# A change to a kernel

A Trainium2 kernel in raw Bass. Each change is traced through the code before it is run; then its result is given, and at the end why.

## The inputs

From the reference program:

~~~python
D_MODEL = 1024
BATCH = 1
SEQ = 128
DEPTH = 1
DEC_BATCH = 1
DEC_SEQ = 2048
PAST_LEN = 256
GRID_W = 64
MIX_POOL = D_MODEL // 2
POOL_WINDOWS = (2, 4, 8, 16)
N_POOL_GROUPS = len(POOL_WINDOWS)
POOL_GROUP_CH = MIX_POOL // N_POOL_GROUPS
SSD_INNER = D_MODEL - MIX_POOL
SSD_HEAD_DIM = 64
SSD_HEADS = SSD_INNER // SSD_HEAD_DIM
SSD_GROUPS = 2
SSD_STATE = 128
CONV_K = 5
CHUNK = 128
CONV_DIM = SSD_INNER + 2 * SSD_GROUPS * SSD_STATE
D_IN_PROJ = MIX_POOL + SSD_INNER + CONV_DIM + 2 * SSD_HEADS
N_EXPERTS = 16
EXPERT_FF = D_MODEL
CAPACITY_FACTOR = 2
N_MOD = 6
POS_BASE = 10000.0
EPS = 1e-6
kernel_name = 'hybrid_pool_ssd_ec_diffusion_step'
~~~

The reference program's inputs, by name, type and shape:

~~~text
x_prompt: float32 [1, 128, 1024]
x_sample: float32 [1, 2048, 1024]
state_ssm_fwd: float32 [1, 1, 8, 64, 128]
state_ssm_bwd: float32 [1, 1, 8, 64, 128]
c: float32 [1, 1024]
c_ctx: float32 [1024]
norm_mix_g: float32 [1, 1024]
w_ada: float32 [1, 1024, 6144]
b_ada: float32 [1, 6144]
w_in: float32 [1, 1024, 2064]
pool_w: float32 [1, 4, 128, 128]
pool_scale: float32 [1, 512]
conv_w: float32 [1, 5, 1024]
conv_b: float32 [1, 1024]
a_log_fwd: float32 [1, 8]
a_log_bwd: float32 [1, 8]
dt_bias_fwd: float32 [1, 8]
dt_bias_bwd: float32 [1, 8]
d_skip: float32 [1, 8]
ssm_norm_g: float32 [1, 512]
w_out: float32 [1, 1024, 1024]
norm_ffn_g: float32 [1, 1024]
w_router: float32 [1, 1024, 16]
w_gate: float32 [1, 16, 1024, 1024]
w_up: float32 [1, 16, 1024, 1024]
w_down: float32 [1, 16, 1024, 1024]
final_norm_g: float32 [1024]
~~~

## The kernel

This version passes the check below. Parts that the changes do not touch are left out, as marked.

~~~python
from contextlib import ExitStack
import numpy as np
import concourse.bass as bass
from concourse import mybir
F32 = mybir.dt.float32
F32R = mybir.dt.float32r
BF16 = mybir.dt.bfloat16
I32 = mybir.dt.int32
U32 = mybir.dt.uint32
ALU = mybir.AluOpType
ACT = mybir.ActivationFunctionType
AX_X = mybir.AxisListType.X
P = 128
D = 1024
KD = D // P
# ... lines 16 to 19 left out
MOD_T = 6 * KD
MIXC = 16
H, HD, NS = 8, 64, 128
HH = 2 * H
# ... lines 24 to 32 left out
C_LAT, C_CTX, G_MIX, G_FFN, G_FIN, G_SSM, S_POOL, B_CONV, W_CONV = 0, 8, 16, 24, 32, 40, 44, 48, 56
# ... lines 34 to 36 left out
SH_A, SC_A, G_A, SH_M, SC_M, G_M = (n * KD for n in range(6))
# ... lines 38 to 40 left out
def over_tiles(eng, count, tasks, lead=2):
    lag_most = max(lag for _, lag in tasks)
    lo = (lag_most + lead + 1) // 2 * 2
    hi = count // 2 * 2
    def step(t, b, j):
        for fn, lag in tasks:
            if isinstance(t, int) and not 0 <= t - lag < count:
# ... lines 48 to 50 left out
    if hi - lo < 4:
        lo = hi = count + lag_most
# ... lines 53 to 58 left out
    for t in range(hi, count + lag_most):
# ... lines 60 to 88 left out
class Kit:
# ... lines 90 to 94 left out
    def ps(self, name, shape, dt=F32):
# ... lines 96 to 99 left out
    def sems(self, name, n):
        return [self.sem(f"{name}{k}") for k in range(n)]
# ... lines 102 to 106 left out
    nc.clear_and_free_semaphores(Kit.used)
    nc.all_engine_barrier()
    Kit.used.clear()
# ... lines 110 to 115 stand in the diff
ROW_SLOT = (1, 0, 2, 3)
NSTART = 3
STRIP = 32
CHUNK_TILES = (3, 3, 3, 4, 4)
CHUNK_LAST = tuple(sum(CHUNK_TILES[:m + 1]) - 1 for m in range(5))
CHUNKS = [(P * (CHUNK_LAST[m] + 1 - n), P * n) for m, n in enumerate(CHUNK_TILES)]
NM = len(CHUNKS)
# ... lines 123 to 129 left out
STEADY = [("conv", t) for t in range(2, 8)] + [("pool", p) for p in POOLS] + [("z", n) for n in range(1, 4)]
NS_COL = len(STEADY)
# ... lines 132 to 144 left out
def early_group(m, q):
    return NM * 0 + 4 * m + q
def steady_group(j, m):
    return 4 * NM + NM * j + m
def bank_of(s):
    r = s - 4 * NM
    if 0 <= r < NM * Z_AT:
# ... lines 152 to 158 left out
def early_order():
    events, turned = [], NSTART
    for m in range(NM):
        while turned < NT and turned <= CHUNK_LAST[m] + (1 if m else 0):
            events.append(("turn", turned))
            turned += 1
        for q in range(4):
# ... lines 166 to 168 left out
            if m + 1 < NM and turned < NT and turned <= CHUNK_LAST[m + 1] + 1:
# ... lines 170 to 180 left out
def front(nc, g, io):
    with ExitStack() as ctx:
        k = Kit(nc, ctx, "front")
        bada, scond = k.sb("bada", [P, MOD_T]), k.sb("scond", [P, KD, STRIP])
        sel_dt = k.sb("sel_dt", [2 * HH, HH])
        stat = k.sb("stat", [P, 2, 4])
        sel = stat[:, :, 3]
# ... lines 188 to 198 stand in the diff
            whi.append(k.sb(f"whi{buf}", [P, KD, P], F32R))
            wraw.append(shared(f"wraw{buf}", [P, KD, P]))
            wlo.append(k.sb(f"wlo{buf}", [P, KD, P], F32R))
        dtraw = shared("dtraw", [P, KD, 2 * HH])
# ... lines 203 to 208 stand in the diff
            prow, pcol = ke.sb("prow", [P, 2, 512]), ke.sb("pcol", [P, 512])
            pack, packb = ke.sb("pack", [NCOL, P]), ke.sb("packb", [MOD_T, P])
            row, ones_row = ke.sb("row", [1, NROW]), ke.sb("ones_row", [1, P])
            wa_slots = ke.sb("wa", [P, NB_FIRST, KD, 512])
            mod_row = ke.sb("mod_row", [P, NB_FIRST, 512])
# ... lines 214 to 221 left out
        ht = shared("ht", [P, KD, T])
        hlo = k.sb("hlo", [P, KD, T], F32R)
        ps = k.ps("ps", [P, 8, 512])
# ... lines 225 to 231 stand in the diff
        def sems(*names):
            return [k.sem(n) for n in names]
        vectors_loaded, consts_made, ones_made, turned, cols_copied, cond_ready, sel_made = sems(
            "vectors_loaded", "consts_made", "ones_made", "turned", "cols_copied", "cond_ready", "sel_made")
        wa_loaded = k.sems("wa_loaded", NB_FIRST)
        block_done, block_copied, mod_turned, mod_chain = sems("block_done", "block_copied", "mod_turned", "mod_chain")
        x_loaded, pos_loaded, pcol_loaded = k.sems("x_loaded", 2), k.sems("pos_loaded", 2), k.sem("pcol_loaded")
        xs_stored = k.dma_sems("xs_stored", 2)
        row_added = k.sem("row_added")
        pos_added, ssq_done, std_done, rstd_done, xn_done, xt_done = sems(
            "pos_added", "ssq_done", "std_done", "rstd_done", "xn_done", "xt_done")
        ht_act, ht_dve, hi_done, lo_done = sems("ht_act", "ht_dve", "hi_done", "lo_done")
        dtw_loaded, w_loaded = k.sem("dtw_loaded"), k.sems("w_loaded", 3)
        whi_done, wlo_done = k.sems("whi_done", 4), k.sems("wlo_done", 4)
        macro_done, u_done, dt_turned, dt_copied = sems("macro_done", "u_done", "dt_turned", "dt_copied")
        z_stored = k.dma_sem("z_stored")
# ... lines 248 to 259 stand in the diff
        hb_stored = k.dma_sems("hb_stored", NB_H)
        g.back_stored = [(hb_stored[b], 16 * len(range(b, N_BACK + 1, NB_H))) for b in range(NB_H)]
        late_stored, z3_stored = k.dma_sem("late_stored"), k.dma_sem("z3_stored")
        w_in = io["w_in"][0].rearrange("(k p) n -> p k n", p=P)
        w_ada = io["w_ada"][0].rearrange("(k p) n -> p k n", p=P)
        mixed = io["mixed"]
        x_lat, x_ctx = io["x_sample"][0], io["x_prompt"][0]
        vecs = [
# ... lines 268 to 277 left out
            (row[:, 0:8], io["dt_bias_fwd"]), (row[:, 8:16], io["dt_bias_bwd"]),
            (row[:, 16:24], io["a_log_fwd"]), (row[:, 24:32], io["a_log_bwd"]),
# ... lines 280 to 286 stand in the diff
        def w_buffer(j):
            return j % 2
# ... lines 289 to 291 left out
        def _(sp):
# ... lines 293 to 328 left out
            sp.dma_start(dtraw[:, :, HH:2 * HH], w_in[:, :, 2048:2048 + HH]).then_inc(dtw_loaded, 16)
# ... lines 330 to 334 left out
            for i in range(4, NT):
                store_x(i - 2)
# ... lines 337 to 354 stand in the diff
                else:
                    sp.wait_ge(macro_done, steady_group(j - 1, 0))
# ... lines 357 to 360 left out
            def store_back(n):
                sp.dma_start(io["back"][n, :, :], hb[:, n % NB_H, :]).then_inc(hb_stored[n % NB_H], 16)
# ... lines 363 to 375 stand in the diff
            for n in range(NB_X):
                load_back(n)
            sp.wait_ge(st_copied, 1)
            store_back(0)
            for at in GAPS:
# ... lines 381 to 385 left out
                if at == (11, 0):
                    load_column(NS_COL - 1)
                if j == NS_COL - 1:
# ... lines 389 to 396 left out
        def _(pool):
            pool.memset(g.ident[:, :], 0.0).then_inc(ones_made, 1)
            pool.memset(g.ones[:, :], 1.0).then_inc(ones_made, 1)
            pool.memset(ones_row[:, :], 1.0).then_inc(ones_made, 1)
            pool.memset(g.eps[:, :], EPS).then_inc(ones_made, 1)
            pool.memset(scond[:, :, :], 0.0).then_inc(ones_made, 1)
# ... lines 403 to 405 left out
            pool.affine_select(out=g.tri_le[:, :], in_=g.ones[:, :], compare_op=ALU.is_ge, fill=0.0,
                               base=0, pattern=[[1, P]], channel_multiplier=-1).then_inc(consts_made, 1)
            pool.affine_select(out=g.tri_ge[:, :], in_=g.ones[:, :], compare_op=ALU.is_ge, fill=0.0,
# ... lines 409 to 429 left out
            def load_piece(x):
# ... lines 431 to 433 left out
                pool.dma_start(zst[:, 0:n], mixed[4, :, t0:t0 + n]).then_inc(z_back, 16)
            def store_piece(x):
# ... lines 436 to 442 stand in the diff
            store_piece(0)
            load_piece(1)
# ... lines 445 to 448 left out
            store("z", 2, 1, u, u_stored[1], (u_done, steady_group(Z_AT + 1, NM)))
# ... lines 450 to 455 left out
            g.mixed_stored = [(z_stored, 16 * (NM + 1)), (u_stored[0], 32), (z3_stored, 16 * (NM + 1)), (u_stored[1], 32),
                              (late_stored, 16 * NM)]
        @block.tensor
        def _(pe):
# ... lines 460 to 473 left out
            def group(s, m, buf):
# ... lines 475 to 479 left out
                if buf is None:
                    for kk in range(KD):
                        for q, h in enumerate((hhi, hlo)):
                            mm = pe.matmul(ps[0:2 * HH, out, 0:n], dtw[:, kk, :], h[:, kk, t0:t0 + n],
                                           start=(kk == 0 and q == 0), stop=(kk == KD - 1 and q == 1))
                else:
                    for kk in range(KD):
                        for q, (wt, h) in enumerate(((whi, hhi), (whi, hlo), (wlo, hhi))):
                            mm = pe.matmul(ps[:, out, 0:n], wt[buf][:, kk, :], h[:, kk, t0:t0 + n],
                                           start=(kk == 0 and q == 0), stop=(kk == KD - 1 and q == 2))
                mm.then_inc(macro_done, 1)
            def dt_turn(m):
                pe.wait_ge(sel_made, 2)
                pe.wait_ge(u_done, early_group(m, 0) + 1)
                for q in range(CHUNK_TILES[m]):
                    i = CHUNKS[m][0] // P + q
# ... lines 496 to 523 stand in the diff
            pe.transpose(ps_bada, packb[:, :], g.ident[0:MOD_T, 0:MOD_T]).then_inc(turned, 1)
            pe.matmul(ps_row, ones_row[:, :], row[:, :], start=True, stop=True).then_inc(turned, 1)
            def block_product(n):
                pe.wait_ge(wa_loaded[n], 16)
                for kk in range(KD):
                    strip = slice(STRIP * (kk % 4), STRIP * (kk % 4) + STRIP)
                    mm = pe.matmul(ps[strip, 4 + n, :], scond[:, kk, :], wa(n)[:, kk, :], start=(kk < 4), stop=(kk >= 4))
                mm.then_inc(block_done, 1)
# ... lines 532 to 540 left out
            keep_running(pe, g, ps[:, 7, 0:P], 24)
# ... lines 542 to 546 left out
            keep_running(pe, g, ps[:, 4, 0:P], 8)
            turn(2, 1)
            keep_running(pe, g, ps[:, 4, 0:P], 16)
            for what, *at in order:
                if what == "turn":
                    turn(at[0])
                elif what == "dt_turn":
# ... lines 554 to 563 left out
            def sums():
                pe.wait_ge(rate_chain, V_RATE)
                pe.matmul(ps_sums[0], g.tri_le[:, :], g.dec[:, :, 0:H], start=True, stop=True)
                pe.matmul(ps_sums[1], g.tri_ge[:, :], g.dec[:, :, H:HH], start=True, stop=True)
# ... lines 568 to 574 stand in the diff
            def turn_back(n):
                pe.wait_ge(xb_loaded[n % NB_X], 16 * (n // NB_X) + 16)
                if n >= 2:
                    pe.wait_ge(xw_done, n - 1)
                    pe.wait_ge(bt_done, n - 1)
                else:
                    pe.wait_ge(u_done, steady_group(Z_AT, 0))
                    pe.wait_ge(rate_act, A_DECAYS)
# ... lines 583 to 587 left out
            def back_state(n):
# ... lines 589 to 591 left out
                if n < 2:
                    pe.wait_ge(st_copied, 1)
                    pe.wait_ge(mod_added, NB - NB_FIRST)
                else:
                    pe.wait_ge(bh_done, n - 1)
                for a in range(2):
# ... lines 598 to 604 stand in the diff
                    group(steady_group(j, m), m, w_buffer(j))
                    if (j, m) == (3, 0):
                        sums()
                    if (j, m) == (10, 2):
                        turn_state()
                    for x in BACK_STATES.get((j, m), ()):
# ... lines 611 to 621 stand in the diff
                act.dma_start(wa(n), w_ada[:, :, 512 * n:512 * n + 512]).then_inc(wa_loaded[n], 16)
            act.wait_ge(turned, 3)
            act.activation(g.cols[:, :], ps_cols, ACT.Copy).then_inc(cols_copied, 1)
# ... lines 625 to 628 left out
            act.activation(scond[:, :, 0], g.cols[:, C_CTX:C_CTX + 8], ACT.Silu).then_inc(cond_ready, 1)
            act.activation(scond[:, :, 1], g.cols[:, C_LAT:C_LAT + 8], ACT.Silu).then_inc(cond_ready, 1)
# ... lines 631 to 643 left out
            def split_part(part, i):
# ... lines 645 to 649 left out
                for kk in range(4 * part, 4 * part + 2):
                    ins = act.activation(ht[:, kk, cols], ps_t[b][:, slot_in(i, kk), :], ACT.Identity,
                                         scale=g.scale_a[:, kk, v:v + 1], bias=g.mod[:, SH_A + kk, v:v + 1])
# ... lines 653 to 656 left out
            def split_x(i):
# ... lines 658 to 660 left out
                for kk in range(4):
                    ins = act.activation(ht[:, kk, cols], ps_t[b][:, kk, :], ACT.Identity,
                                         scale=g.scale_a[:, kk, v:v + 1], bias=g.mod[:, SH_A + kk, v:v + 1])
# ... lines 664 to 670 left out
            def copy_out(s, m, dst_u, func=ACT.Copy):
                act.wait_ge(macro_done, s + 1)
                for po, pn, uo in pieces(*CHUNKS[m]):
                    ins = act.activation(dst_u[:, uo:uo + pn], ps[:, bank_of(s), po:po + pn], func)
                ins.then_inc(u_done, 1)
            def early_out(m, q):
                s, n = early_group(m, q), CHUNKS[m][1]
                if q == 0:
                    if m:
                        act.wait_ge(z_stored, 16 * (m + 1))
                    act.wait_ge(macro_done, s + 1)
                    act.activation(zst[0:2 * HH, 0:n], ps[0:2 * HH, bank_of(s), 0:n], ACT.Copy).then_inc(u_done, 1)
                elif q == 3:
                    act.wait_ge(dt_turned, m + 1)
                    act.wait_ge(macro_done, s + 1)
                    act.activation(zst[:, 0:n], ps[:, bank_of(s), 0:n], ACT.Copy).then_inc(u_done, 1)
                    act.wait_ge(u_done, s + 1)
                    t0, at = CHUNKS[m][0], 0
                    for n1 in ((CTX, n - CTX) if m == 0 else (n,)):
                        act.dma_start(mixed[4, :, t0 + at:t0 + at + n1], zst[:, at:at + n1]).then_inc(z_stored, 16)
# ... lines 691 to 695 left out
            def block_out(n):
                act.wait_ge(block_done, BLOCKS.index(n) + 1)
                act.activation(mod_row[:, ROW_SLOT[n], :], ps[:, 4 + n, :], ACT.Copy).then_inc(block_copied, 1)
# ... lines 699 to 711 left out
            act.activation(dtw[:, :, 0:HH], dtraw[:, :, HH:2 * HH], ACT.Copy).then_inc(whi_done[3], 1)
# ... lines 713 to 718 left out
            for what, *at in order:
# ... lines 720 to 729 left out
                elif what == "product":
                    waiting.append(at)
            for group in waiting:
                if group == [NM - 1, 3]:
                    split_w(0, 2)
                early_out(*group)
            act.wait_ge(dt_turned, NM)
            act.activation(g.dt_raw[:, :, :].rearrange("p i h -> p (i h)"), ps_dt, ACT.Copy).then_inc(dt_copied, 1)
# ... lines 738 to 752 stand in the diff
                act.activation(g.dec[:, :, :], g.dec[:, :, :], ACT.Exp, scale=-1.0).then_inc(rate_act, 1)
            def rate_log():
                act.wait_ge(rate_chain, V_RATE)
                act.activation(g.nacum[:, :, :], g.dt_raw[:, :, :], ACT.Ln).then_inc(rate_act, 1)
            def rate_decays():
                act.wait_ge(rate_chain, V_SUMS)
                act.activation(g.wend[:, :, :], g.wend[:, :, :], ACT.Exp).then_inc(rate_act, 1)
                act.activation(g.dec[:, :, :], ps_tot, ACT.Exp).then_inc(rate_act, 1)
# ... lines 761 to 770 left out
            def z_piece(x):
                n = CHUNKS[x][1]
                act.wait_ge(z_back, 16 * x + 16)
                act.activation(zst[:, 0:n], zst[:, 0:n], ACT.Silu).then_inc(z_silu, 1)
            for j, (kind, n) in enumerate(STEADY):
                if j + 1 < NS_COL and j != LATE_W[0]:
# ... lines 777 to 783 left out
                elif j < POOL_AT + 2:
                    act.wait_ge(conv_done, j + 1)
                elif j < Z_AT + 2:
                    act.wait_ge(p_done, j - POOL_AT - 1)
                else:
# ... lines 789 to 796 stand in the diff
                        copy_b(x)
                    if (j, m) == LATE_W:
# ... lines 799 to 806 left out
                elif j == 1:
                    rate_log()
                elif j == 3:
                    rate_decays()
        @block.vector
        def _(dve):
            dve.wait_ge(consts_made, 1)
            dve.tensor_reduce(sel, g.ident[:, :].rearrange("p (s w) -> p w s", w=STRIP)[:, 0:2, :], AX_X, ALU.add
# ... lines 815 to 829 left out
            def modulate_part(part, i):
# ... lines 831 to 833 left out
                for kk in range(4 * part + 2, 4 * part + 4):
                    ins = dve.tensor_scalar(ht[:, kk, cols], ps_t[b][:, slot_in(i, kk), :], g.scale_a[:, kk, v:v + 1],
                                            g.mod[:, SH_A + kk, v:v + 1], ALU.mult, ALU.add)
# ... lines 837 to 842 left out
            def add_blocks(part):
                base = 4 * part
                dve.wait_ge(mod_turned, 2 * part + 2)
                for n in (part, 2 + part):
                    dve.tensor_tensor(g.mod[:, 4 * n:4 * n + 4, :], ps[:, 4 + n, 0:8].rearrange("p (m w) -> p m w", w=2),
# ... lines 848 to 851 left out
                dve.tensor_tensor(g.scale_a[:, kks, :], g.mod[:, SC_A + 4 * part:SC_A + 4 * part + 4, :], gains, ALU.mult
# ... lines 853 to 856 left out
            def modulate(i):
# ... lines 858 to 860 left out
                for kk in range(4, KD):
                    ins = dve.tensor_scalar(ht[:, kk, cols], ps_t[b][:, kk, :], g.scale_a[:, kk, v:v + 1],
                                            g.mod[:, SH_A + kk, v:v + 1], ALU.mult, ALU.add)
# ... lines 864 to 893 left out
            dve.tensor_tensor(dtw[:, :, HH:2 * HH], dtraw[:, :, HH:2 * HH], dtw[:, :, 0:HH].bitcast(F32),
# ... lines 895 to 912 left out
            def conv(t):
                b = t % 2
                chain.start(t)
                dve.wait_ge(u_done, early_group(NM - 1, 1 + t) + 1 if t < 2 else steady_group(t - 2, NM))
# ... lines 917 to 933 left out
            def pooling(x):
# ... lines 935 to 940 left out
                dve.wait_ge(u_done, steady_group(POOL_AT + x, NM))
# ... lines 942 to 948 left out
                while 2 * half < win:
# ... lines 950 to 959 left out
                for first, stride, e in ((U_CTX, U_LAT - U_CTX, 0), (U_CTX + CTX - 8, U_END - U_CTX - CTX, 8)):
                    inv = g.rows[:, R_EDGE + 16 * p + e:R_EDGE + 16 * p + e + 8]
                    for seq in range(2):
                        o = first + seq * stride
                        link(dve.tensor_tensor(out[:, o:o + 8], sums[:, o:o + 8], inv, ALU.mult))
# ... lines 965 to 974 stand in the diff
                ins.then_inc(rate_chain, 1)
                assert value in (None, rates[0])
                dve.wait_ge(rate_chain, rates[0])
            v, e, z2, poly, z = g.dt_raw, g.dec, g.nacum, g.v_acum, g.wend
            def rate_start():
                dve.wait_ge(dt_copied, 1)
# ... lines 981 to 984 left out
            def rate_softplus():
                dve.wait_ge(rate_act, A_EXP)
# ... lines 987 to 997 left out
            def rate_sums():
                dve.wait_ge(sums_done, 1)
                dve.wait_ge(rate_act, A_LN)
# ... lines 1001 to 1004 left out
            def rate_weights():
                dve.wait_ge(rate_act, A_DECAYS)
# ... lines 1007 to 1026 left out
            def scale_router():
                dve.wait_ge(mod_added, NB - NB_FIRST)
                gains = g.cols[:, G_FFN:G_FFN + 8].unsqueeze(2).broadcast_to([P, KD, 2])
                dve.tensor_tensor(g.scale_m[:, :, :], g.mod[:, SC_M:SC_M + 8, :], gains, ALU.mult).then_inc(mod_chain, 1)
# ... lines 1031 to 1035 left out
            split_w(1, 2)
            conv(1)
            rate_start()
# ... lines 1039 to 1046 stand in the diff
                    pooling(j - POOL_AT)
                if j == 0:
                    rate_softplus()
                elif j == 2:
                    rate_sums()
                elif j == 4:
# ... lines 1053 to 1055 left out
                for m in range(NM):
                    for x in BACK_STATES.get((j, m), ()):
                        carry(x)
                    for x in BACK_TURNS.get((j, m), ()):
# ... lines 1060 to 1076 left out
def prelude(nc, g, io):
    with ExitStack() as ctx:
# ... lines 1079 to 1083 left out
        ps_st, ps_w = k.ps("ps_st", [P, 512]), k.ps("ps_w", [P, 4, P])
        ps_a, ps_row = k.ps("ps_a", [P, 2, 512]), k.ps("ps_row", [P, 4, 512])
# ... lines 1086 to 1128 left out
        def _(pe):
            def row_part(x):
                w, half = x // 2, x % 2
                for kk in range(4):
                    at = G_A + 4 * half + kk
                    mm = pe.matmul(ps_row[:, x, P * kk:P * kk + P], g.mod[:, at:at + 1, w].broadcast_to([P, P]),
                                   g.ident[:, :], start=True, stop=True)
                mm.then_inc(row_done, 1)
            def turn_sums(q):
# ... lines 1138 to 1142 left out
                for i in range(4 * q, min(4 * q + 4, NT)):
                    mm = pe.matmul(ps_a[0:N3, q % 2, P * (i % 4):P * (i % 4) + P], stack[:, i, :], g.identb[:, :],
                                   start=True, stop=True)
                mm.then_inc(sums_turned, 1)
# ... lines 1147 to 1206 left out
def mixer(nc, g, io):
    with ExitStack() as ctx:
# ... lines 1209 to 1231 left out
        b0, b1, b2 = k.ps("b0", [P, 512]), k.ps("b1", [P, 512]), k.ps("b2", [P, 512])
        b34 = k.ps("b34", [P, 2, 512])
        b5 = k.ps("b5", [P, 512])
        b67 = k.ps("b67", [P, 2, 512])
# ... lines 1236 to 1243 left out
        hb_loaded = k.sems("hb_loaded", 2)
# ... lines 1245 to 1338 left out
        def _(pe):
            def decay_rows(i, quads):
                for q in quads:
# ... lines 1342 to 1348 left out
                    elif i:
# ... lines 1350 to 1428 left out
            def project(i, half):
# ... lines 1430 to 1433 left out
                elif half == 0:
# ... lines 1435 to 1445 left out
                elif i == END - 1:
                    pe.wait_ge(S["xa_done"], i)
                elif i:
# ... lines 1449 to 1460 left out
            def fold(f):
                if f == 0:
                    pe.wait_ge(g.wo_loaded[0], 32)
                elif f == 2:
                    pe.wait_ge(S["xt_done"], 1)
                elif f == 4:
                    pe.wait_ge(g.wo_loaded[1], 32)
                elif f == FOLDS:
                    pe.wait_ge(S["so_out"], 2)
                elif f == 7:
# ... lines 1471 to 1473 left out
            def sum_shift():
                pe.wait_ge(g.wr_loaded, 16)
                pe.wait_ge(S["resid_done"], SHIFT_AT - 1)
                for kk in range(KD):
                    ins = pe.matmul(shift_bank[0:2, 0:NE], g.mod[:, SH_M + kk, :], g.wr[:, kk, :],
# ... lines 1479 to 1487 left out
            def turn_rows(i, part):
# ... lines 1489 to 1492 left out
                elif i < END - 2:
# ... lines 1494 to 1502 left out
            def route(i):
# ... lines 1504 to 1513 left out
                for kk in range(KD):
                    s = STRIP * (kk % 4)
                    ins = pe.matmul(route_bank(i)[s:s + STRIP, 0:P], g.wrs[:, w, kk, :], h2t[:, kk, :], start=(kk < 4), stop=(kk >= 4))
# ... lines 1517 to 1580 left out
        def _(act):
# ... lines 1582 to 1619 left out
            def high(i):
# ... lines 1621 to 1630 left out
                elif i:
# ... lines 1632 to 1703 left out
        def _(dve):
# ... lines 1705 to 1827 left out
            link(dve.tensor_reduce(strips[:, :], g.ident[:, :].rearrange("p (s w) -> p w s", w=STRIP)[:, 0:NE, :], AX_X, ALU.add))
# ... lines 1829 to 1877 left out
NV = 5
# ... lines 1879 to 1890 left out
def selection(nc, g, io):
    assert CAP_C == 16
    with ExitStack() as ctx:
        k = Kit(nc, ctx, "selection")
        thr, after = k.sb("thr", [P, 1], I32), k.sb("after", [P, 1], I32)
# ... lines 1896 to 1916 left out
        gt, eq, sel = (k.sb(n, [P, NT, NE], BF16) for n in ("gt", "eq", "sel"))
# ... lines 1918 to 1920 left out
        ps_cnt = k.ps("ps_cnt", [P, NE])
        ps_rank = k.ps("ps_rank", [P, NT, NE])
        ps_row = k.ps("ps_row", [P, 2, D])
        ps_gt_bank = k.ps("ps_gt_bank", [P, 512])
# ... lines 1925 to 1927 left out
        gcond, gsel = k.sb("gcond", [P, KD, STRIP]), k.sb("gsel", [P, 2])
        gw_loaded = k.sem("gw_loaded")
        ps_aff = k.ps("ps_aff", [P, 3, P])
# ... lines 1931 to 1938 left out
        row_done, row_copied = k.sem("row_done"), k.sem("row_copied")
# ... lines 1940 to 1955 left out
        def _(sp):
            w_ada = io["w_ada"][0].rearrange("(k p) n -> p k n", p=P)
            for h in range(4):
                at = G_M * P + 512 * (h // 2)
                sp.dma_start(gw[:, h, :, :], w_ada[:, 4 * (h % 2):4 * (h % 2) + 4, at:at + 512]).then_inc(gw_loaded, 16)
# ... lines 1961 to 1965 left out
            sp.wait_ge(row_copied, STRIPS_OUT)
            sp.dma_start(gsum[STRIP_BIAS:STRIP_BIAS + 1, :, :], io["b_ada"][:, G_M * P:G_M * P + D].rearrange("o (b c) -> o b c", b=2)
                         ).then_inc(gw_loaded, 16)
        @block.gpsimd
        def _(pool):
# ... lines 1971 to 1984 left out
            pool.tensor_copy(ones_b[:, :], g.ones[:, :]).then_inc(made, 1)
# ... lines 1986 to 2000 left out
            gain_table(pool.tensor_copy(gcond[:, :, 0:2], g.mod[:, G_M:G_M + KD, :]), 2)
            gain_table(pool.tensor_tensor(gsel[:, :], g.ident[:, 0:2], g.ident[:, STRIP:STRIP + 2], ALU.add), 3)
            gain_table(pool.tensor_tensor(gsel[:, :], gsel[:, :], g.ident[:, 2 * STRIP:2 * STRIP + 2], ALU.add), 4)
            gain_table(pool.tensor_tensor(gsel[:, :], gsel[:, :], g.ident[:, 3 * STRIP:3 * STRIP + 2], ALU.add), 5)
# ... lines 2005 to 2038 left out
        def _(act):
# ... lines 2040 to 2047 left out
            def copy_strips(b):
                act.wait_ge(row_done, 2 + b + 1)
                act.activation(gsum[:, b, :], ps_strips[b], ACT.Copy).then_inc(row_copied, 1)
            def copy_gain(x, half, v):
                cols = slice(512 * half, 512 * half + 512)
                act.wait_ge(row_done, STRIPS_OUT + x)
                act.activation(g.gm_rows[:, v, cols], ps_row[:, 1 - v, cols], ACT.Copy).then_inc(row_copied, 1)
            def copy_final(half):
                cols = slice(512 * half, 512 * half + 512)
                act.wait_ge(row_done, half + 1)
                act.activation(g.fg[:, cols], ps_row[:, 0, cols], ACT.Copy).then_inc(row_copied, 1)
# ... lines 2059 to 2079 left out
        def _(pe):
# ... lines 2081 to 2088 left out
            def spread_final(half):
                for kk in range(4 * half, 4 * half + 4):
                    mm = pe.matmul(ps_row[:, 0, P * kk:P * kk + P], g.cols[:, G_FIN + kk:G_FIN + kk + 1].broadcast_to([P, P]),
                                   g.ident[:, :], start=True, stop=True)
                mm.then_inc(row_done, 1)
            def gain_half(h):
                b, part = h // 2, h % 2
                if part == 0:
                    pe.wait_ge(made, MADE + G_MADE)
                    pe.wait_ge(gw_loaded, GAIN_LOADED)
                    if b:
                        pe.wait_ge(row_copied, 2)
                for kk in range(4):
                    mm = pe.matmul(ps_strips[b][STRIP * kk:STRIP * kk + STRIP, :], gcond[:, 4 * part + kk, :], gw[:, h, kk, :],
                                   start=(part == 0), stop=(part == 1))
                if part:
                    mm.then_inc(row_done, 1)
            def gain_row(half, v):
                pe.wait_ge(row_copied, STRIPS_OUT)
# ... lines 2108 to 2119 left out
            def compact_context():
                pe.wait_ge(ctx_steps, C_HOT)
                hot = onehot_c[:, :, :].rearrange("p e c -> p (e c)")
                for h in range(2):
                    mm = pe.matmul(ps_got[:, h, :], hot[:, P * h:P * h + P], g.vals[:, 0, :, :].rearrange("p e v -> p (e v)"),
                                   start=True, stop=True)
                mm.then_inc(ctx_steps, 1)
# ... lines 2127 to 2144 left out
            def turn_back(dst, src):
                for h in range(2):
                    mm = pe.transpose(dst[:, P * h:P * h + P], src[:, P * h:P * h + P], g.ident[:, :])
                mm.then_inc(flags_turned, 1)
            pe.wait_ge(row_copied, STRIPS_OUT + len(GAIN_ROWS))
# ... lines 2150 to 2154 left out
            pe.matmul(ps_cnt[:, :], g.ones[:, :], over_e[:, :], start=True, stop=True).then_inc(sum_done, 1)
            for flags, ready, ranks in ((eq, eq_copied, ps_rank), (gt, gt_copied, ps_rank_gt)):
                pe.wait_ge(ready, 1)
                pe.matmul(ranks[:, lat, :], tri_b[:, :], flags[:, lat, :], start=True, stop=False, skip_group_check=True)
                for t in range(1, NT - 1):
                    mm = pe.matmul(ranks[:, t + 1:NT, :], ones_b[:, :],
                                   flags[:, t:t + 1, :].broadcast_to([P, NT - 1 - t, NE]), start=False, stop=True,
                                   skip_group_check=True)
                mm.then_inc(rank_done, 1)
# ... lines 2164 to 2166 left out
        def _(dve):
# ... lines 2168 to 2183 left out
            count = [0]
            def link(ins):
                count[0] += 1
                ins.then_inc(chain, 1)
                dve.wait_ge(chain, count[0])
# ... lines 2189 to 2277 left out
            link(dve.tensor_tensor(sel[:, lat, :], le[:, lat, :], gt[:, lat, :], ALU.add))
            dve.wait_ge(rank_done, 2)
            link(dve.scalar_tensor_tensor(rank[:, lat, :], ps_rank_gt[:, lat, :], FAR - 1.0, rank[:, lat, :], ALU.add, ALU.add))
            link(dve.scalar_tensor_tensor(g.pos[:, lat, :], sel[:, lat, :], -FAR, rank[:, lat, :], ALU.mult, ALU.add))
CH = 256
NCH = 12
RAW, RING = 3, 4
# ... lines 2285 to 2299 left out
def experts(nc, g, io):
    with ExitStack() as ctx:
# ... lines 2302 to 2503 left out
        def _(pe):
            def compact(e):
# ... lines 2506 to 2508 left out
                for t in range(NT - 1):
                    if first_tiles(e, 1):
                        pe.wait_ge(hot_done, t + 1)
                    mm = pe.matmul(ps_i[:, :, 0:NV], onehot[:, t, :], val_e[:, t, :, :], start=(t == 0), stop=(t == NT - 2))
                mm.then_inc(comp_done, 1)
# ... lines 2514 to 2536 left out
            def sum_context(half):
                pe.wait_ge(yt_done, LAST * 8 + 6 + half)
                for h in range(2):
                    pe.wait_ge(ctx_scaled, C_GATED + 2 * h + half + 1)
                    mm = pe.matmul(ps_r[:, 1 + half, :], token_c[:, h, :], gated[:, h, 512 * half:512 * half + 512],
                                   start=(h == 0), stop=(h == 1))
                mm.then_inc(ctx_turned, 1)
# ... lines 2544 to 2573 left out
            def product(dst, c, m, rhi, rlo, hidden_from=None, by_halves=False):
                cols = slice(P * m, P * m + P)
                for kk in range(KD):
# ... lines 2577 to 2580 left out
                    for q, (w, r) in enumerate(((whi, rhi), (whi, rlo), (wlo, rhi))):
                        mm = pe.matmul(dst, w[:, c % RING, kk, cols], r[:, kk, :], start=(kk == 0 and q == 0),
                                       stop=(kk == KD - 1 and q == 2))
                mm.then_inc(ring_done, 1)
# ... lines 2585 to 2649 left out
        def _(act):
# ... lines 2651 to 2657 left out
            def rows_in(e, kk):
                act.wait_ge(xin_done, e * 8 + (kk + 1))
                act.activation(xf[:, kk, :], ps_x[:, 0, 0:CAP_L], ACT.Identity,
                               scale=g.scale_m[:, kk, 1:2], bias=g.mod[:, SH_M + kk, 1:2]).then_inc(xf_act, 1)
            def start_rows(kk, a):
                act.wait_ge((ctx_turned, xin_done)[a], first_count(kk, a))
                act.activation(xf[:, kk, P * a:P * a + P], first_block(kk, a), ACT.Identity,
                               scale=g.scale_m[:, kk, 1:2], bias=g.mod[:, SH_M + kk, 1:2]).then_inc((ctx_scaled, xf_act)[a], 1)
            def context_in(kk):
                act.wait_ge(ctx_turned, kk + 1)
                act.activation(kept_c[:, kk, :, :].rearrange("p e c -> p (e c)"), start_bank(kk)[:, 0:NE * CAP_C], ACT.Identity,
                               scale=g.scale_m[:, kk, 0:1], bias=g.mod[:, SH_M + kk, 0:1]).then_inc(ctx_scaled, 1)
# ... lines 2670 to 2800 left out
        def _(dve):
# ... lines 2802 to 2864 left out
            def rows_in(e, kk):
                dve.wait_ge(xin_done, e * 8 + (kk + 1))
                dve.tensor_scalar(xf[:, kk, :], ps_x[:, 1, 0:CAP_L], g.scale_m[:, kk, 1:2],
                                  g.mod[:, SH_M + kk, 1:2], ALU.mult, ALU.add).then_inc(xf_dve, 1)
            def start_rows(kk, a):
                dve.wait_ge((ctx_turned, xin_done)[a], first_count(kk, a))
                dve.tensor_scalar(xf[:, kk, P * a:P * a + P], first_block(kk, a), g.scale_m[:, kk, 1:2],
                                  g.mod[:, SH_M + kk, 1:2], ALU.mult, ALU.add).then_inc((ctx_chain, xf_dve)[a], 1)
# ... lines 2873 to 3028 left out
def build(nc, io):
    Kit.used.clear()
    with ExitStack() as ctx:
# ... lines 3032 to 3035 left out
        g.ident, g.ones = k.sb("ident", [P, P]), k.sb("ones", [P, P])
        g.tri_le, g.tri_ge = k.sb("tri_le", [P, P]), k.sb("tri_ge", [P, P])
        g.cols, g.rows = k.sb("cols", [P, NCOL]), k.sb("rows", [P, NROW])
        g.mod = k.sb("mod", [P, MOD_T, 2])
# ... lines 3040 to 3047 left out
        with ExitStack() as part:
# ... lines 3049 to 3065 left out
            g.mz_loaded, g.mp_loaded, g.xs_loaded = (kk.sems(n, 2) for n in ("mz_loaded", "mp_loaded", "xs_loaded"))
            g.wo_loaded = kk.sems("wo_loaded", 3)
# ... lines 3068 to 3072 left out
        g.raw, g.w_loaded = k.sb("raw", [P, RAW, KD, CH]), k.sems("w_loaded", RAW)
# ... lines 3074 to 3115 left out
~~~

## The check

Each version is built for the chip and then run in the instruction-level simulator with its race detector on. The run must end, and the outputs must be finite and agree with the reference within bounds. A version can fail by a data race, a semaphore race, a deadlock, NaN or inf, wrong values, a read of memory that it has not written, or a refusal by the build. The simulator fills memory that was never written with NaN and refuses most reads of bytes that still belong to an earlier tile. The race detector takes semaphore waits and drains, with what follows from them, as order. Queue order serves between TensorE's matmuls and transposes, except in the row-tile case below; on another engine it does not order a compute instruction's write after an earlier compute instruction's read, whatever the distance. It also counts as data races, when nothing orders them, two engines on one PSUM bank and 32-partition quadrant, reads included; two matmuls from different row tiles of one tiling mode into one bank and quadrant; and two Pool instructions in which different Q7 cores both read or both write the same 16 partitions, the cores being counted from each operand's start partition. A wait on an engine's compute instruction covers its earlier compute instructions. Most reads of SBUF or PSUM bytes last written under another tensor's name are refused, padding included.

## Change 1, to the kernel above

~~~diff
--- before.py
+++ after.py
@@ -110,6 +110,9 @@
 def tile_cols(i):
     return bass.ds(i * P, P)
 NB, NB_FIRST = 10, 4
+MODC = 256
+NPIECE, NQ_BUF = 4, 4
+PIECES = {1: 3, 2: 5, 3: 6, 4: 6, 5: 6, 6: 6, 7: 4, 8: 6, 9: 6}
 NB_X, NB_H = 3, 3
 BLOCKS = (0, 2, 1, 3)
 BLOCK_SLOT = (0, 2, 1, 3)
@@ -188,11 +191,11 @@
         def shared(name, shape):
             with ExitStack() as short:
                 return Kit(nc, short, "shared").sb(name, shape)
-        whalf = None
+        wq = None
         whi, wraw, wlo = [], [], []
         for buf in range(3):
             if buf == 2:
-                whalf = shared("whalf", [P, KD // 2, 512])
+                wq = shared("wq", [P, NQ_BUF, KD // NPIECE, MODC])
                 with ExitStack() as short:
                     kb = Kit(nc, short, "back")
                     xw, bt, st = kb.sb("xw", [P, 2, 512]), kb.sb("bt", [P, 2, 256]), kb.sb("st", [P, 4, NS])
@@ -203,6 +206,8 @@
         dtw = k.sb("dtw", [P, KD, 2 * HH], F32R)
         u = k.sb("u", [P, 2, UW])
         zst = k.sb("zst", [P, 512])
+        macc = ([zst[:, MODC * v:MODC * v + MODC] for v in range(2)],
+                [b[:, :, :].rearrange("p k n -> p (k n)") for b in (scond, dtraw)])
         with ExitStack() as early:
             ke = Kit(nc, early, "early")
             xin, xn = ke.sb("xin", [P, 2, D]), ke.sb("xn", [P, 2, D])
@@ -225,7 +230,7 @@
         ps_t = [ps[:, 2 * b:2 * b + 2, :].rearrange("p a (k n) -> p (a k) n", n=P) for b in range(2)]
         ps_cols, ps_bada, ps_row = ps[:, 2, 0:NCOL], ps[:, 2, 128:128 + MOD_T], ps[:, 2, 256:256 + NROW]
         ps_dt = ps[:, 4, 0:NT * HH]
-        ps_block, ps_mod = ps[:, 4, :], ps[:, 3, 0:8].rearrange("p (m w) -> p m w", w=2)
+        ps_mod = [ps[:, b, 0:8].rearrange("p (m w) -> p m w", w=2) for b in (4, 3)]
         ps_sums = [ps[:, 1, o:o + NT * H].rearrange("p (i h) -> p i h", h=H) for o in (0, 256)]
         ps_tot = ps[:, 2, 0:NT * HH].rearrange("p (i h) -> p i h", h=HH)
         ps_x, ps_b, ps_s = ps[:, 1:3, :], (ps[:, 0, 0:256], ps[:, 5, 0:256]), ps[:, 3:5, :]
@@ -248,12 +253,12 @@
         pads_zero, conv_chain, conv_done, silu_done = sems("pads_zero", "conv_chain", "conv_done", "silu_done")
         acc_stored, u_stored = k.dma_sems("acc_stored", 2), k.dma_sems("u_stored", 2)
         pool_chain, p_done = sems("pool_chain", "p_done")
-        half_loaded, half_done, row_copied, row_turned, mod_added = sems(
-            "half_loaded", "half_done", "row_copied", "row_turned", "mod_added")
+        piece_loaded = k.sems("piece_loaded", NQ_BUF)
+        mod_ops, sums_made, mod_added = sems("mod_ops", "sums_made", "mod_added")
         z_back, z_silu = sems("z_back", "z_silu")
         rate_chain, rate_act, sums_done = sems("rate_chain", "rate_act", "sums_done")
         V_MAG, V_RATE, V_SUMS = 2, 18, 21
-        A_EXP, A_LN, A_DECAYS = 2, 3, 5
+        A_COND, A_EXP, A_LN, A_DECAYS = 1, 3, 4, 6
         st_loaded, st_turned, st_copied, xb_loaded = k.sem("st_loaded"), k.sem("st_turned"), k.sem("st_copied"), k.sems("xb_loaded", NB_X)
         xb_turned, xw_done, bt_done, bs_done, bh_chain, bh_done = sems(
             "xb_turned", "xw_done", "bt_done", "bs_done", "bh_chain", "bh_done")
@@ -280,7 +285,13 @@
             (row[:, 32:40], io["d_skip"]), (row[:, 40:104], io["edge_inv"]),
         ]
         order = early_order()
-        NHALF = 2 * (NB - NB_FIRST)
+        NUNIT = 2 * (NB - NB_FIRST)
+        def pieces_by(j):
+            return sum(PIECES.get(i, 0) for i in range(j + 1))
+        def sum_step(u):
+            return min(j for j in range(NS_COL) if pieces_by(j) >= NPIECE * (u + 1)) + 1
+        def cond_of(kk, v):
+            return g.mod[:, G_M + kk, v:v + 1]
         def wa(n):
             return wa_slots[:, BLOCK_SLOT[n], :, :]
         block = ctx.enter_context(nc.Block())
@@ -337,18 +348,18 @@
                 load_x(i)
             for i in range(NT - 2, NT):
                 store_x(i)
-            half = 0
-            def load_half():
-                nonlocal half
-                if half >= NHALF:
-                    return
-                if half:
-                    sp.wait_ge(half_done, half)
-                else:
-                    sp.wait_ge(macro_done, 4 * NM)
-                n, part = NB_FIRST + half // 2, half % 2
-                sp.dma_start(whalf[:, :, :], w_ada[:, 4 * part:4 * part + 4, 512 * n:512 * n + 512]).then_inc(half_loaded, 16)
-                half += 1
+            piece = 0
+            def load_pieces(count):
+                nonlocal piece
+                while piece < min(count, NPIECE * NUNIT):
+                    u, r, b = piece // NPIECE, piece % NPIECE, piece % NQ_BUF
+                    if piece >= NQ_BUF:
+                        sp.wait_ge(mod_ops, 4 * (piece - NQ_BUF + 1))
+                    else:
+                        sp.wait_ge(macro_done, 4 * NM)
+                    at = 512 * NB_FIRST + MODC * u
+                    sp.dma_start(wq[:, b, :, :], w_ada[:, 2 * r:2 * r + 2, at:at + MODC]).then_inc(piece_loaded[b], 16)
+                    piece += 1
             def load_column(j):
                 if j < 2:
                     sp.wait_ge(macro_done, early_group(NM - 1, 1 + j) + 1)
@@ -363,13 +374,11 @@
             for j in range(NS_COL - 1):
                 load_column(j)
                 if j == 1:
-                    load_half()
+                    load_pieces(NQ_BUF)
                 if j >= 2:
-                    load_half()
-                    load_half()
-            while half < NHALF:
-                load_half()
-            sp.wait_ge(half_done, NHALF)
+                    load_pieces(pieces_by(j - 1) + 1)
+            load_pieces(NPIECE * NUNIT)
+            sp.wait_ge(sums_made, NUNIT)
             sp.dma_start(st[:, :, :], io["state_ssm_bwd"][0, 0].rearrange("(a h) d n -> (h d) a n", a=4)).then_inc(st_loaded, 16)
             for b in range(2):
                 sp.wait_ge(acc_stored[b], 32 * 6)
@@ -436,7 +445,7 @@
                 t0, n = CHUNKS[x]
                 pool.wait_ge(z_silu, x + 1)
                 pool.dma_start(mixed[4, :, t0:t0 + n], zst[:, 0:n]).then_inc(late_stored, 16)
-            pool.wait_ge(row_turned, NB - NB_FIRST)
+            pool.wait_ge(sums_made, NUNIT)
             pool.wait_ge(z_stored, 16 * (NM + 1))
             load_piece(0)
             store("z", 1, 0, u, u_stored[0], (u_done, steady_group(Z_AT, NM)))
@@ -496,28 +505,20 @@
                     mm = pe.matmul(ps_dt[:, HH * i:HH * i + HH], zst[0:2 * HH, P * q:P * q + P], sel_dt[:, :],
                                    start=True, stop=True)
                 mm.then_inc(dt_turned, 1)
-            def mod_half(h):
-                pe.wait_ge(half_loaded, 16 * h + 16)
-                if h == 0:
-                    pe.wait_ge(dt_copied, 1)
-                elif h % 2 == 0:
-                    pe.wait_ge(row_copied, h // 2)
-                for kk in range(4):
-                    mm = pe.matmul(ps_block[STRIP * kk:STRIP * kk + STRIP, :], scond[:, 4 * (h % 2) + kk, :], whalf[:, kk, :],
-                                   start=(h % 2 == 0), stop=(h % 2 == 1))
-                mm.then_inc(half_done, 1)
+            def mod_sum(u):
+                pe.wait_ge(mod_ops, 2 * KD * (u + 1))
+                if u % 2 == 0 and u >= 4:
+                    pe.wait_ge(mod_added, u // 2 - 1)
+                for m in range(2):
+                    for v in range(2):
+                        mm = pe.matmul(ps_mod[u // 2 % 2][:, 2 * (u % 2) + m, v:v + 1], macc[u % 2][v][:, P * m:P * m + P], g.ones[:, 0:1],
+                                       start=True, stop=True)
+                mm.then_inc(sums_made, 1)
             def turn_block(n):
                 pe.wait_ge(block_copied, BLOCKS.index(n) + 1)
                 for m in range(4):
                     tr = pe.matmul(ps[:, 4 + n, 2 * m:2 * m + 2], mod_row[:, ROW_SLOT[n], P * m:P * m + P], sel, start=True, stop=True)
                 tr.then_inc(mod_turned, 1)
-            def turn_row(n):
-                pe.wait_ge(row_copied, n + 1)
-                if n:
-                    pe.wait_ge(mod_added, n)
-                for m in range(4):
-                    tr = pe.matmul(ps_mod[:, m, :], zst[:, P * m:P * m + P], sel, start=True, stop=True)
-                tr.then_inc(row_turned, 1)
             pe.wait_ge(vectors_loaded, 16 * len(vecs))
             pe.wait_ge(consts_made, 1)
             pe.transpose(ps_cols, pack[:, :], g.ident[0:NCOL, 0:NCOL]).then_inc(turned, 1)
@@ -568,7 +569,7 @@
                 pe.matmul(ps_tot, g.ones[:, :], g.dec[:, :, :], start=True, stop=True).then_inc(sums_done, 1)
             def turn_state():
                 pe.wait_ge(st_loaded, 16)
-                pe.wait_ge(row_copied, NB - NB_FIRST)
+                pe.wait_ge(mod_added, NB - NB_FIRST - 1)
                 for a in range(4):
                     ins = pe.transpose(ps_s[:, 1, P * a:P * a + P], st[:, a, :], g.ident[:, :])
                 ins.then_inc(st_turned, 1)
@@ -598,7 +599,6 @@
                     mm = pe.matmul(ps_s[:, b, 256 * a:256 * a + 256], bt[:, b, P * a:P * a + P],
                                    xw[:, b, 256 * a:256 * a + 256], start=True, stop=True)
                 mm.then_inc(bs_done, 1)
-            h = 0
             for j, (kind, n) in enumerate(STEADY):
                 pe.wait_ge(wlo_done[w_buffer(j)], w_count(j))
                 for m in range(NM):
@@ -611,11 +611,10 @@
                         back_state(x)
                     for x in BACK_TURNS.get((j, m), ()):
                         turn_back(x)
-                    if m in (1, 3) and 1 <= j and h < NHALF:
-                        mod_half(h)
-                        h += 1
-                    if m == 2 and j >= 2 and j - 2 < NB - NB_FIRST:
-                        turn_row(j - 2)
+                    if m == 2:
+                        for x in range(NUNIT):
+                            if sum_step(x) == j:
+                                mod_sum(x)
         @block.scalar
         def _(act):
             for n in BLOCKS:
@@ -738,15 +737,8 @@
             def conv_silu(t):
                 act.wait_ge(conv_done, t + 1)
                 act.activation(acc[:, t % 2, U_CTX:U_END], acc[:, t % 2, U_CTX:U_END], ACT.Silu).then_inc(silu_done, 1)
-            def row_out(n):
-                act.wait_ge(half_done, 2 * n + 2)
-                if n:
-                    act.wait_ge(row_turned, n)
-                else:
-                    act.wait_ge(z_stored, 16 * (NM + 1))
-                act.activation(zst[:, :], ps_block, ACT.Copy).then_inc(row_copied, 1)
             def keep_cond():
-                act.activation(g.mod[:, G_M:G_M + KD, :], scond[:, :, 0:2], ACT.Copy)
+                act.activation(g.mod[:, G_M:G_M + KD, :], scond[:, :, 0:2], ACT.Copy).then_inc(rate_act, 1)
             def rate_exp():
                 act.activation(g.rows[:, R_ALOG:R_ALOG + HH], g.rows[:, R_ALOG:R_ALOG + HH], ACT.Exp).then_inc(rate_act, 1)
                 act.wait_ge(rate_chain, V_MAG)
@@ -789,8 +781,6 @@
                     act.wait_ge(u_stored[0], 32)
                 for m in range(NM):
                     copy_out(steady_group(j, m), m, u[:, j % 2, :], ACT.Silu if kind == "z" else ACT.Copy)
-                    if m == 3 and 1 <= j <= NB - NB_FIRST:
-                        row_out(j - 1)
                     if (j, m) == (10, 2):
                         copy_state()
                     for x in BACK_TURNS.get((j, m), ()):
@@ -965,10 +955,28 @@
                         link(dve.tensor_tensor(out[:, o:o + 8], out[:, o:o + 8], u[:, b, o:o + 8], ALU.subtract))
                 dve.nop().then_inc(p_done, 1)
             def add_mod(n):
-                dve.wait_ge(row_turned, n + 1)
+                dve.wait_ge(sums_made, 2 * n + 2)
                 at = 4 * (NB_FIRST + n)
-                dve.tensor_tensor(g.mod[:, at:at + 4, :], ps_mod[:, :, :],
+                dve.tensor_tensor(g.mod[:, at:at + 4, :], ps_mod[n % 2],
                                   bada[:, at:at + 4].unsqueeze(2).broadcast_to([P, 4, 2]), ALU.add).then_inc(mod_added, 1)
+            def multiply(x):
+                u, r, b = x // NPIECE, x % NPIECE, x % NQ_BUF
+                dve.wait_ge(piece_loaded[b], 16 * (x // NQ_BUF) + 16)
+                if x == 0:
+                    dve.wait_ge(z_stored, 16 * (NM + 1))
+                    dve.wait_ge(rate_act, A_COND)
+                if r == 0 and u >= 2:
+                    dve.wait_ge(sums_made, u - 1)
+                for half in range(2):
+                    kk = 2 * r + half
+                    for v in range(2):
+                        if kk == 0:
+                            ins = dve.tensor_scalar(macc[u % 2][v], wq[:, b, half, :], cond_of(kk, v), None, ALU.mult)
+                        else:
+                            dve.wait_ge(mod_ops, 4 * x + 2 * half + v - 1)
+                            ins = dve.scalar_tensor_tensor(macc[u % 2][v], wq[:, b, half, :], cond_of(kk, v), macc[u % 2][v],
+                                                           ALU.mult, ALU.add)
+                        ins.then_inc(mod_ops, 1)
             rates = [0]
             def rate(ins, value=None):
                 rates[0] += 1
@@ -1039,8 +1047,11 @@
             for j, (kind, n) in enumerate(STEADY):
                 if 1 <= j < NS_COL - 1 and j != LATE_W[0]:
                     split_w(w_buffer(j + 1), w_count(j + 1))
-                if 0 <= j - 2 < NB - NB_FIRST:
-                    add_mod(j - 2)
+                for x in range(NB - NB_FIRST):
+                    if sum_step(2 * x + 1) == j:
+                        add_mod(x)
+                for x in range(pieces_by(j - 1), pieces_by(j)):
+                    multiply(x)
                 if kind == "conv":
                     conv(n)
                 elif kind == "pool":
~~~

### Trace

1. The diff hunk by hunk.
- Constants: MODC=256, NPIECE=4, NQ_BUF=4 and the PIECES table.
- SBUF: `whalf` [P,4,512] becomes `wq` [P,4,2,256], the same 2048 words per partition. `macc` views sit on zst, scond and dtraw.
- PSUM: `ps_mod` is now a pair, banks 4 and 3; `ps_block` goes.
- Semaphores: piece_loaded[4], mod_ops and sums_made replace the half_/row_ ones. A_COND is added, and A_EXP, A_LN, A_DECAYS rise by one.
- Helpers: NUNIT, pieces_by, sum_step, cond_of.
- SP: load_pieces replaces load_half; the state load now follows `sums_made`.
- Pool: waits `sums_made` before load_piece(0).
- PE: mod_sum replaces mod_half and turn_row; turn_state waits mod_added 5; calls come at m==2.
- ACT: row_out is gone; keep_cond increments rate_act.
- DVE: add_mod moves, multiply is added.

2. Counts. PIECES accumulates to 3, 8, 14, 20, 26, 32, 36, 42, 48 for j=1..9. NUNIT is 2*(10-4)=12 and needs 48 pieces, so the table is complete. `sum_step(u)` is the first j with the running total at least 4(u+1), plus one. For u=0..11 it gives 3, 3, 4, 5, 5, 6, 7, 7, 8, 9, 10, 10. The largest is 10, reached by u=10 and u=11.

3. Views. zst gives two 256-word halves. scond is 8*32=256 words, and dtraw is 8*2*16=256. `shared` frees dtraw at once and dtw has the same shape, so the two probably overlap. Could a multiply overwrite weights the PE still needs? The dt products end before `dt_copied`, and rate_start waits `dt_copied` before the DVE loop. The first operation of a unit (kk==0) is a plain multiply that fills the view, so nothing is read under an old name. The scond reader keep_cond is covered by `rate_act, A_COND` at x==0. zst is covered by `z_stored, 16*(NM+1)`.

4. DVE chain. Operation index is 4x+2*half+v, and its predecessor on the same view is two earlier. The wait `4*x + 2*half + v - 1` is the count including that predecessor. For x=0, half=1, v=0 it waits 1, and the v=0 operation was the first. For x=20 (u=5, r=0), the wait is sums_made 4, so mod_sum(3) has read macc[1]. x=44 (u=11) waits 10, so mod_sum(9) is done. All operands are fp32 with [P,1] scalars in SBUF. The order closes.

5. Condition rows. keep_cond writes g.mod 40..47. add_mod writes 4*(4+n)..+3 for n=0..5, that is 16..39. No overlap, so cond_of stays intact.

6. wq ring. Piece p refills slot p%4 after mod_ops 4(p-3), which covers piece p-4. Can SP stall? After load_column(3) it loads up to 9 pieces; piece 8 needs mod_ops 20, reached by DVE iteration 2 with pieces 3..7, whose data SP has already issued. In the middle, after load_column(6), the limit is 27: piece 26 needs piece 22, multiplied in iteration 5, which needs only column 6. At j=10 the limit clips to 48, and piece 47 needs piece 43 from iteration 9. The ring runs.

7. PSUM. mod_sum(4) returns to bank 4 after `mod_added` 1, that is add_mod(0). mod_sum(6) uses bank 3 after mod_added 2. For turn_state, ps_s[:,1] is bank 4; its last mod user is n=4, and mod_added 5 covers add_mod(4). Units 10 and 11 go to bank 3. bank_of is partly left out, so the steady groups' banks cannot be confirmed.

8. DVE against PE. add_mod calls fall at j=3, 5, 6, 7, 9, 10, each needing sums from the same PE column at m=2. Does PE in turn need something later from DVE? Column j's weights are split in DVE iteration j-1, and mod_sum at column j needs multiplies of iteration j-1 at the latest. Between these two engines there is no cycle.

9. The state load. SP executes `load_pieces(NPIECE * NUNIT)`, then `sp.wait_ge(sums_made, NUNIT)`, then the DMA of `st` with `.then_inc(st_loaded, 16)`. So st_loaded rises only after sums_made reaches 12, which is the increment of mod_sum(11). By step 2, mod_sum(11) runs at column 10.

10. The place inside column 10. The PE body for (10,2) is, in order: `group(...)`, `if (j, m) == (10, 2): turn_state()`, the BACK_STATES calls, the BACK_TURNS calls, then `if m == 2:` with mod_sum(x). turn_state begins with `pe.wait_ge(st_loaded, 16)`. At that point mod_sum ran for u=0..9 only, so sums_made is 10. Could an earlier column have issued units 10 and 11? The test is `sum_step(x) == j`, and pieces_by(8)=42 is below 44 and 48, so both fall on j=10. Could another instruction raise st_loaded? The only printed increment is on that SP DMA.

11. The cycle: PE waits for st_loaded at (10,2). SP waits for sums_made 12. Only the PE raises sums_made, in instructions behind its own wait. Before the change SP waited for half_done 12, whose last increment came at column 6, far ahead of turn_state; the new pacing moves it behind. Pool, waiting for the same sums_made 12, stops too, as does DVE in add_mod(5), which is called in iteration 10.

12. Weighing. The accumulation chain, the ring, the bank turns and the aliasing close on printed lines, apart from the unseen bank_of. The cycle in steps 9 to 11 is independent of timing and met on every schedule. The forecast is a hang in the front block at column 10, group 2, with sums_made at 10.

Verdict before the run: it deadlocks (chance of passing: 3 in 100).

### Result

The version deadlocked.

~~~text
DeadlockException: Deadlock detected!
simulate(): machine quiescent with 10 timeline(s) still parked — deadlock:
  Core 0: PE waits for SP, SP waits for PE.
  The program has branches, so an instruction said to be still to come may never run.
  Core 0: PE is stuck at I-2735 (EventSemaphore, just before kernel.py:574): front_st_loaded (Sem172) is 0 and must be >= 16. SP I-338 (DMACopy, kernel.py:382) would add 16, but SP is stuck at it.
  Core 0: SP is stuck at I-338 (DMACopy, kernel.py:382): front_sums_made (Sem165) is 10 and must be >= 12. PE I-2745 (Matmult, kernel.py:514) would add 1, but comes 9 instructions after I-2735, where PE is stuck; 1 more instruction would add to it.
  Core 0: ACT is stuck at I-3820 (EventSemaphore, just before kernel.py:757): front_st_turned (Sem173) is 0 and must be >= 1. PE I-2739 (Matmult, kernel.py:574) would add 1, but comes 4 instructions after I-2735, where PE is stuck.
  Core 0: DVE is stuck at I-4862 (TensorTensor, kernel.py:960): front_sums_made (Sem165) is 10 and must be >= 12. PE I-2745 (Matmult, kernel.py:514) would add 1, but comes 9 instructions after I-2735, where PE is stuck; 1 more instruction would add to it.
~~~

## Trying a fix

Steps 9 to 11 found this fault. PE I-2735 is `turn_state` waiting for `front_st_loaded` 16; SP I-338 is the `st` load, held at `front_sums_made` 10 of 12. PE I-2745, nine instructions behind, belongs to the missing sums. Issuing both sums before `turn_state` cuts the cycle and also frees DVE.

~~~diff
--- before.py
+++ after.py
@@ -606,4 +606,8 @@
                     if (j, m) == (3, 0):
                         sums()
+                    if m == 2:
+                        for x in range(NUNIT):
+                            if sum_step(x) == j:
+                                mod_sum(x)
                     if (j, m) == (10, 2):
                         turn_state()
@@ -612,8 +616,4 @@
                     for x in BACK_TURNS.get((j, m), ()):
                         turn_back(x)
-                    if m == 2:
-                        for x in range(NUNIT):
-                            if sum_step(x) == j:
-                                mod_sum(x)
         @block.scalar
         def _(act):
~~~

`mod_sum(10)` and `mod_sum(11)` need `mod_ops` 176 and 192 and `mod_added` 4, all available from DVE through iteration 9. They raise `sums_made` to 12, so SP can load `st` before PE's wait must pass. The space, the counts and the order between `wq` and `st` stay unchanged. The remaining risk is a race or a second wait in the left-out lines, likely in `bank_of` or the late back-state schedule, hidden until now; it weighs moderately. Chance of passing: 85 in 100.

The patched version passed the check.

The run confirms that issuing the sums before `turn_state()` clears the deadlock with no race or wrong value in the simulator; the patched version was not run on a chip. It cures the fault and keeps the change. The `st` load still starts only after `sums_made` 12, so it cannot begin before column 10, where `turn_state()` waits for it. By the printed code, a wait of SP on `mod_ops` 192 would also cut the cycle; this was not run, and whether it is free of races rests partly on left-out lines, among them the placement of the buffers that SP loads next.

## Why change 1 failed

The deciding rule comes from the code and the message: a wait stays closed if increments that it needs come, in program order, behind another engine's wait that itself depends on it. Before the change, SP waited on `half_done`, whose last increment lay columns ahead of `turn_state()`.

A chip would hang too: the Trainium skill's "Debugging Trainium Hangs" page names an unsatisfiable set of semaphore waits as a cause.

The trace in hindsight. The forecast before the run of change 1 was right, and steps 9 to 11 decided it. The message gives the same counts and confirms the DVE stop in `add_mod(5)`. The trace did not mention ACT's stop on `st_turned`, a consequence. Pool's stop follows from the code, but the printed part of the message does not show it. Step 3's "probably overlap" was a guess about allocation, and step 7 left the steady banks open because `bank_of` is partly omitted. The deadlock settles neither; the patched version keeps both the views and the banks and was accepted by the check.

To carry over. When work is re-paced to later loop steps and a semaphore is renamed in another engine's wait, compute the step of the increment that completes the wait and compare its place, inside that step too, with every wait that the same engine makes earlier on the waiting engine's output, directly or through other engines.
